# A change to a kernel

A Trainium2 kernel in raw Bass. Each change is traced through the code before it is run; then its result is given, and at the end why.

## The inputs

From the reference program:

~~~python
D_MODEL = 1024
BATCH = 1
SEQ = 256
DEPTH = 1
CHUNK = 64
N_ATTN_HEADS = 8
HEAD_DIM = 64
D_ATTN = N_ATTN_HEADS * HEAD_DIM
D_LRU = D_MODEL - D_ATTN
N_LRU_BLOCKS = 8
LRU_BLOCK = D_LRU // N_LRU_BLOCKS
CONV_WIDTH = 4
LRU_C = 8.0
N_IDX_HEADS = 8
IDX_DIM = 64
TOPK_MAX = 256
Q_BLOCK = 128
NUM_BUCKETS = 32
MAX_DISTANCE = 128
D_FF = 2816
N_MOD = 9
EPS = 1e-6
SPLIT_SIZES = (D_ATTN, D_ATTN, D_ATTN, N_IDX_HEADS * IDX_DIM, IDX_DIM, N_IDX_HEADS, D_LRU, D_LRU)
D_IN = sum(SPLIT_SIZES)
DEPTH_2 = 2
GRID_W = 64
CTX_LEN = 256
N_MIXERS = 3
ROPE_THETA = 10000.0
NEG_INF = -1e30
MLA_V = 64
MLA_HEADS = D_MODEL // MLA_V
MLA_NOPE = 64
MLA_ROPE = 32
MLA_QK = MLA_NOPE + MLA_ROPE
MLA_Q_LORA = 12 * MLA_V
MLA_KV_LORA = 4 * MLA_V
DIFF_HD = 64
DIFF_HEADS = D_MODEL // (2 * DIFF_HD)
DIFF_WIDTH = DIFF_HEADS * 2 * DIFF_HD
SWA_HD = 64
SWA_HEADS = D_MODEL // SWA_HD
SWA_KV_HEADS = 4
SWA_GROUP = SWA_HEADS // SWA_KV_HEADS
WINDOW = 128
PEER_HEADS = 8
PEER_KEYS = 128
def setup_inputs(seed=0):
    out = dict(first_inputs(seed))
    for name, value in second_inputs(seed + 1).items():
        if name != "x":
            out[name + "_2"] = value
    return out
def setup_inputs(seed=0):
    import zlib
    import numpy as np
    out = dict(_drawn_inputs(seed))
    spreads = {}
    factors = {'lru_conv_b': 3.784,
     'lru_b_a': 8.0,
     'lru_b_i': 8.0,
     'ffn2_post_g': 3.282,
     'norm_mix_2': 8.0,
     'norm_ffn_2': 4.815,
     'mla_g_cq_2': 8.0,
     'mla_g_ckv_2': 8.0,
     'mla_g_q_2': 8.0,
     'mla_g_k_2': 8.0,
     'diff_g_q_2': 8.0,
     'diff_g_k_2': 8.0,
     'diff_g_sub_2': 8.0}
    for name, (base, spread) in spreads.items():
        noise = np.random.default_rng([zlib.crc32(name.encode()), seed]).standard_normal(out[name].shape)
        drawn = base * np.exp(spread * noise) if base else spread * noise
        out[name] = jnp.asarray(drawn.astype(out[name].dtype))
    for name, factor in factors.items():
        out[name] = (out[name] * factor).astype(out[name].dtype)
    return out
~~~

## The kernel

This version passes the check below. Parts that the changes do not touch are left out, as marked.

~~~python
from contextlib import ExitStack
import itertools
import numpy as np
import concourse.bass as bass
from concourse import mybir
F32 = mybir.dt.float32
F32R = mybir.dt.float32r
U32 = mybir.dt.uint32
I32 = mybir.dt.int32
ALU = mybir.AluOpType
ACT = mybir.ActivationFunctionType
AX = mybir.AxisListType
P = 128
D = 1024
DT = D // P
SEQ = 256
# ... lines 17 to 19 left out
D_FF = 2816
FT = D_FF // P
HEADS1 = 8
HD = 64
TOPK = 64
CHUNK = 64
MLA_HEADS = 16
MLA_NOPE = 64
MLA_ROPE = 32
MLA_QK = MLA_NOPE + MLA_ROPE
DIFF_HEADS = 8
PEER_HEADS = 8
# ... lines 32 to 37 left out
RING = 4
# ... lines 39 to 44 left out
CHUNKS = [
# ... lines 46 to 61 left out
N_RING = N_CHUNKS - SKIPPED
# ... lines 63 to 76 left out
    at, out = 0, {}
# ... lines 78 to 84 left out
    def __init__(self, sem, base):
        self.sem, self.base = sem, base
    def at(self, n):
        return n + self.base
class Chain:
    def __init__(self, eng, counted):
        self.eng, self.counted, self.n = eng, counted, 0
# ... lines 92 to 104 left out
        self.split = as_parts("arena_split", self.arena, [P, SPLIT])
# ... lines 106 to 133 left out
        self.ps = ctx.enter_context(nc.psum_tensor("ps", [P, 8, 512], F32))
        self.ps_half = self.ps[:].bitcast(mybir.dt.float16)
        self.ident = self.row("ident")
# ... lines 137 to 145 left out
    def count_of(self, name, n):
        base = self.totals.get(name, 0)
        self.totals[name] = base + n
        return Signal(self.sem(name), base)
    def stage(self):
        self.stages += 1
        return self.stages - 1
# ... lines 153 to 156 left out
        at, width = COL_AT[name]
# ... lines 158 to 160 left out
        at, width = ROW_AT[name]
# ... lines 162 to 164 left out
    def room(self, at, *shape, arena=None):
        n = int(np.prod(shape))
        assert at + n <= (2 * HALF_LEN if arena is self.half else ARENA), (at, shape)
        flat = (self.arena if arena is None else arena)[:, at:at + n]
        if len(shape) == 1:
            return flat
        names = "abcde"[:len(shape)]
        return flat.rearrange(f"p ({' '.join(names)}) -> p {' '.join(names)}",
                              **{c: s for c, s in zip(names[1:], shape[1:])})
    def wait_chunk(self, pe, chunk, i=0):
        pe.wait_ge(self.loaded[chunk % RING], i * 16 + 16 * (chunk // RING + 1))
    def tile(self, chunk, t, n=1):
        return self.ring[:, chunk % RING, t * P:(t + n) * P]
# ... lines 178 to 182 left out
    done = peel
# ... lines 184 to 190 left out
def first(f, n):
    return isinstance(f, int) and f < n
def one(i):
    return bass.ds(i, 1) if not isinstance(i, int) else slice(i, i + 1)
PARTS = ((0, 0), (0, 1), (1, 0))
PARTS_BY_TOKENS = ((0, 0), (1, 0), (0, 1))
class SplitWeights:
    def __init__(self, k, g, n, at, bufs=2):
        self.k, self.g, self.n, self.bufs = k, g, n, bufs
        self.ahead = 0
        self.w = k.split_room(at, bufs, 2, TILES * P)
        self.highs = k.count_of("weights_high", n)
        self.used = k.count_of("weights_used", n)
# ... lines 204 to 229 left out
    def tile(self, r, part, t, n=1):
        return self.w[:, r % self.bufs, part, t * P:(t + n) * P]
EARLY = 2
def early_products(pe, ready, w, h, out, shared, chunks=EARLY):
    def tile(c, t):
        for j in range(2):
            for a, b in PARTS:
                mm = pe.matmul(out(c, j), w.tile(c, a, j * DT + t), h[b][:, t, :],
                               start=t == 0 and a == b and (j == 0 or not shared), stop=True, skip_group_check=True)
        return mm
# ... lines 240 to 273 left out
    def __init__(self, k, side, lam):
        self.k, self.s, self.silu, self.lam = k, k.stage(), side.silu, lam
        self.cols_load = k.count_of("cols_load", 16)
        self.load = k.count_of("small_loads", 16)
        self.cond_high = k.count_of("cond_high", 1)
        self.cond_low = k.count_of("cond_low", 1)
        self.pair = k.count_of("pair_sum_ready", 1)
        self.x_load = k.x_load = k.count_of("x_loads", 16)
        self.late = k.late_load = k.count_of("late_loads", 16 * 3)
# ... lines 283 to 310 left out
    def __init__(self, k, setup):
        self.k, self.s, self.setup = k, k.stage(), setup
        self.rows_done = MOD_HEAD // 2
        self.copied = k.count_of("mod_rows_copied", self.rows_done)
        self.turned = k.count_of("mod_turned", self.rows_done)
        self.added = k.count_of("mod_added", self.rows_done)
        self.row = k.room(0, 2, 512)
        self.w = SplitWeights(k, FIRST["mod1"], MOD_HEAD, 6144, bufs=4)
# ... lines 319 to 363 left out
        bias = k.col("b_ada")
# ... lines 365 to 385 left out
        lru = k.lru_w[:].rearrange("p a b c -> p (a b c)")
# ... lines 387 to 396 left out
        self.steps = k.count_of("side_steps", sum(DT * len(c) for g in self.groups for _, _, c in g))
# ... lines 398 to 444 left out
        self.done = 0
# ... lines 446 to 452 left out
        for b, which in blocks:
# ... lines 454 to 467 left out
class SideTurn:
    def __init__(self, side, g, ms, bank, blocks=(), layer=None, column=0):
        self.side, self.g, self.bank, self.blocks, self.layer = side, g, bank, blocks, layer
        self.column = column
        self.which = [i for i, (_, m, _, _) in enumerate(side.totals[g]) if m in ms]
        self.turned = side.k.count_of("side_turned", 1)
        self.added = side.k.count_of("side_added", 1)
        self.gained = side.k.count_of("side_gained", 1)
    def tensor(self, pe):
        side, k = self.side, self.side.k
# ... lines 478 to 485 left out
    def vector(self, dve):
        side, k = self.side, self.side.k
        dve.wait_ge(self.turned.sem, self.turned.at(1))
        for n, i in enumerate(self.which):
            layer, m, cond, _ = side.totals[self.g][i]
            at = slice(m * DT, (m + 1) * DT)
            if layer is None:
                out, bias = k.mod1[:, at], k.col("b_ada", m * DT, DT)
            else:
                out, bias = k.mod2[:, layer, at, cond - 1], k.col("b_ada2", N_MOD2 * layer + m * DT, DT)
            turned = k.ps[:, self.bank, self.column + n * DT:self.column + (n + 1) * DT]
            last = dve.tensor_tensor(out, turned, bias, ALU.add)
# ... lines 498 to 502 left out
def mean_root(k, act, sums_ready, T, width, root_ready, region=None):
    act.wait_ge(sums_ready.sem, sums_ready.at(1))
    act.activation(k.root[:, 0:T], k.ps[:, 0, 0:T], ACT.Sqrt, bias=k.eps[:, 0:1],
                   scale=1.0 / width).then_inc(root_ready.sem, 1)
class Norm(Stage):
    source = None
    split_before = False
    def __init__(self, k, parts, high=None, before=None, after=None, sq=None, late=None):
        self.late = late
        self.sq = k.hT if sq is None else sq
        self.k, self.s, self.parts, self.high, self.before, self.after = k, k.stage(), parts, high, before, after
# ... lines 514 to 526 left out
    def scalar(self, act):
# ... lines 528 to 535 left out
        for turn in (self.before, self.late):
# ... lines 537 to 539 left out
        for t in range(DT):
            for lo, hi, _, shift in self.parts:
# ... lines 542 to 544 left out
                last = act.activation(out[:, t, lo:hi], k.hT[:, t, lo:hi], ACT.Identity, bias=shift[:, t:t + 1])
                if self.high is not None:
                    last.then_inc(self.highs.sem, 1)
                else:
                    last.then_inc(self.written.sem if n < DT * len(self.parts) else k.stage_done, 1)
# ... lines 550 to 555 left out
        for turn in (self.late, self.after):
            if turn:
                turn.tensor(pe)
    def vector(self, dve):
        k = self.k
        k.enter(dve, self.s)
        T = self.hi - self.lo
# ... lines 563 to 591 left out
class PostNorm(Stage):
    ahead = source = None
    def __init__(self, k, gain, at, before, after=None):
        self.k, self.s, self.gain, self.before, self.after = k, k.stage(), gain, before, after
        self.y = k.ps[:, 2:6, :].rearrange("p b (two t) -> p (b two) t", two=2)
        self.sq = k.room(at, DT, SEQ)
        self.squares = k.count_of("norm_squares", DT)
        self.sums = k.count_of("norm_sums", 1)
        self.root = k.count_of("norm_root", 1)
        self.inverse = k.count_of("norm_inverse", 1)
        self.scaled = k.count_of("post_scaled", DT)
        self.x_ready = k.count_of("x_ready", DT - 1)
# ... lines 604 to 648 left out
class FeedForward(Stage):
    BANKS = (0, 1, 6, 7)
    def __init__(self, k, name, h, side, group):
        self.k, self.s, self.h, self.side, self.group = k, k.stage(), h, side, group
        self.w = SplitWeights(k, FIRST[name + "_up"], FT + FT // 2, 0)
        self.act = k.split_room(8192 + 2048, 2, FT, SEQ)
        at = 10240 + 2 * FT * SEQ
        self.silu = k.room(at, 2, SEQ)
        self.raw = k.room(at + 2 * SEQ, 2, SEQ)
        self.silu_ready = k.count_of("ffn_silu", FT)
        self.hidden = k.count_of("ffn_hidden", FT)
        self.high = k.count_of("ffn_hidden_high", FT)
        self.low = k.count_of("ffn_hidden_low", FT)
    def wait_output(self, eng):
        eng.wait_ge(self.w.used.sem, self.w.used.at(FT + FT // 2))
    def tensor(self, pe):
# ... lines 665 to 667 left out
        def up(f, r, i):
# ... lines 669 to 673 left out
            for j in range(2):
                n = 0
                for t in range(DT):
                    for a, b in PARTS:
                        mm = pe.matmul(k.ps[:, self.BANKS[r % 4], j * SEQ:(j + 1) * SEQ], w.tile(r, a, j * DT + t),
                                       self.h[b][:, t, :], start=n == 0, stop=n == 3 * DT - 1)
                        n += 1
            mm.then_inc(w.used.sem, 1)
        def down(c, r, i):
            w.wait(pe, c + FT)
            for j in range(2):
                pe.wait_ge(self.low.sem, c * 2 + self.low.at(j + 1))
                for t in range(DT):
                    for a, b in PARTS:
                        mm = pe.matmul(k.ps[:, 2 + t // 2, (t % 2) * SEQ:(t % 2 + 1) * SEQ], w.tile(r + FT, a, j * DT + t),
                                       self.act[:, b, one(c * 2 + j), :].rearrange("p a t -> p (a t)"),
                                       start=first(c, 1) and j == 0 and t % 2 == 0 and a == b, stop=True,
                                       skip_group_check=True)
            mm.then_inc(w.used.sem, 1)
        each_chunk(pe, FT, up)
        each_chunk(pe, FT // 2, down, peel=1)
    def scalar(self, act):
        k, w = self.k, self.w
        k.enter(act, self.s)
        def high(f, r):
            act.wait_ge(self.hidden.sem, f + self.hidden.at(1))
            act.activation(self.act[:, 0, one(f), :].rearrange("p a t -> p (a t)"), self.raw[:, r % 2, :], ACT.Copy)\
# ... lines 701 to 741 left out
        each_chunk(dve, FT, up, peel=FT)
# ... lines 743 to 748 left out
class Projections(Stage):
    ORDER = (7, 8, 6, 4, 5, 9, 10, 0, 1, 2, 3)
    CHUNKS = len(ORDER)
    def __init__(self, k, h, index, lru):
        self.k, self.s, self.h, self.index, self.lru = k, k.stage(), h, index, lru
        self.w = SplitWeights(k, FIRST["w_in"], self.CHUNKS + 2, k.mix.scratch)
        self.proj, self.v = k.mix.proj, k.mix.v
        self.copied = k.count_of("proj_copied", self.CHUNKS + 1)
    def wait_bank(self, pe):
        pe.wait_ge(self.lru.acts.sem, self.lru.acts.at(2))
    def tensor(self, pe):
        k, w = self.k, self.w
        early_products(pe, self.ready, w, self.h, lambda c, j: k.ps[:, c, j * SEQ:(j + 1) * SEQ], shared=True)
        for c in range(EARLY, self.CHUNKS):
            w.wait(pe, c)
            pe.wait_ge(self.copied.sem, self.copied.at(c - 1))
# ... lines 765 to 772 left out
            if 4 <= c < 8:
                pe.wait_ge(self.copied.sem, self.copied.at(c))
# ... lines 775 to 790 left out
    def scalar(self, act):
        k, w = self.k, self.w
        k.enter(act, self.s)
        act.dma_start(k.mix.bias, k.io["rel_table"]).then_inc(k.bias_ready.sem, 16)
        act.wait_ge(self.ready.after.turned.sem, self.ready.after.turned.at(1))
        act.dma_start(k.lru_w[:], k.io["lru_w"]).then_inc(k.late_load.sem, 16)
        for c in range(self.CHUNKS):
            w.wait_used(act, c)
            w.high(act, c + 2, c + 2)
            act.activation(self.proj[:, 2 * c:2 * c + 2, :].rearrange("p a t -> p (a t)"), k.ps[:, c % 2, :],
                           ACT.Copy).then_inc(self.copied.sem, 1)
            if c == 2:
                self.lru.exponential(act)
            elif 4 <= c < 8:
                self.index.relus_of(act, c - 4)
            elif c == 8:
                self.lru.sigmoids(act, 0)
            elif c == 9:
                self.lru.sigmoids(act, 1)
            elif c == 10:
                self.lru.gelu(act)
        w.wait_used(act, self.CHUNKS + 1)
        act.activation(self.v, k.ps[:, 2:4, :], ACT.Copy).then_inc(self.copied.sem, 1)
        self.lru.decays(act)
    def vector(self, dve):
        k, w, index, lru = self.k, self.w, self.index, self.lru
# ... lines 817 to 819 left out
        for c in range(EARLY, self.CHUNKS + 2):
            w.low(dve, c, c)
            if c in (3, 4):
                dve.wait_ge(self.copied.sem, self.copied.at(c - 2))
# ... lines 824 to 842 left out
class MixRoom:
    def __init__(self, k):
        self.proj = k.room(0, 22, SEQ)
        self.v = k.room(5632, 2, 512)
        self.mergedT = k.room(6656, DT, SEQ)
        self.scratch = 8704
        self.bias = k.room(18944, 2, HEADS1, SEQ)
        self.xl, self.ki, self.wi, self.qi, self.gl, self.q, self.kk = 0, 4, 5, 6, 10, 14, 18
class Recurrence:
    def __init__(self, k):
        self.k = k
        m, at = k.mix, 23040
# ... lines 855 to 857 left out
        self.dve_chain = k.count_of("lru_dve_chain", 200)
        self.conv = k.count_of("lru_conv", 1)
        self.gates = k.count_of("lru_gates", 1)
        self.steps = k.count_of("lru_steps", 10)
# ... lines 862 to 866 left out
        chain = self.chain = Chain(dve, self.dve_chain)
# ... lines 868 to 870 left out
    def exponential(self, act):
        act.wait_ge(self.steps.sem, self.steps.at(1))
        act.activation(self.sp[:, 3, :], self.sp[:, 1, :], ACT.Exp).then_inc(self.acts.sem, 1)
# ... lines 874 to 890 left out
        sp, chain = self.sp, self.chain
# ... lines 892 to 914 left out
    def sigmoids(self, act, g):
# ... lines 916 to 918 left out
        out, bias = self.t["ri"[g]], ("b_a", "b_i")[g]
        for c in range(4):
            last = act.activation(out[:, c, :], k.ps[:, 4 + 2 * g + c // 2, (c % 2) * SEQ:(c % 2 + 1) * SEQ], ACT.Sigmoid,
                                  bias=k.col(bias, c, 1))
        if g:
            last.then_inc(self.acts.sem, 1)
    def gelu(self, act):
        act.activation(self.t["gelu"], self.gl, ACT.Gelu_apprx_tanh).then_inc(self.acts.sem, 1)
    def scale_gates(self, dve):
        t, sp = self.t, self.sp
        dve.wait_ge(self.acts.sem, self.acts.at(2))
        for c in range(4):
            last = dve.tensor_scalar(t["r"][:, c, :], t["r"][:, c, :], sp[:, 9, c:c + 1], None, ALU.mult)
        last.then_inc(self.steps.sem, 1)
        self.chain(dve.tensor_tensor(t["i"], t["i"], t["xc"], ALU.mult))
    def decays(self, act):
# ... lines 935 to 937 left out
        act.activation(t["a"], t["r"], ACT.Exp).then_inc(self.acts.sem, 1)
    def vector(self, dve, step):
        t, chain = self.t, self.chain
# ... lines 941 to 969 left out
    def roots(self, act):
        k = self.k
        act.wait_ge(self.sums.sem, self.sums.at(1))
        act.activation(k.root[:, 0:SEQ], k.ps[:, 7, 0:SEQ], ACT.Sqrt, bias=k.eps[:, 0:1],
                       scale=1.0 / 512).then_inc(self.acts.sem, 1)
# ... lines 975 to 981 left out
class Indexer:
    def __init__(self, k):
        self.k = k
        at = 6656
# ... lines 986 to 989 left out
        self.turned = k.count_of("index_weights_turned", 1)
        self.scores = k.count_of("index_scores", 16)
        self.relus = k.count_of("index_relus", 16)
        self.added = k.count_of("index_added", 17)
        self.dve_chain = k.count_of("index_dve_chain", 100)
    def place(self, u):
        return u // 4 % 2, u % 4 + u // 8 * 4
    def turn(self, pe):
# ... lines 998 to 1000 left out
        mm.then_inc(self.turned.sem, 1)
    def products(self, pe, group):
        k, m = self.k, self.k.mix
        for u in range(4 * group, 4 * group + 4):
# ... lines 1005 to 1008 left out
            pe.matmul(k.ps[:, 4 + u % 4, 0:SEQ], m.proj[half, m.qi + h // 2, q * P:(q + 1) * P], m.proj[half, m.ki, :],
                      start=True, stop=True).then_inc(self.scores.sem, 1)
    def relus_of(self, act, group):
        k = self.k
        for u in range(4 * group, 4 * group + 4):
            act.wait_ge(self.scores.sem, self.scores.at(u + 1))
            if u >= 4:
                act.wait_ge(self.added.sem, self.added.at(u - 2))
            act.activation(self.relu[:, u % 4, :], k.ps[:, 4 + u % 4, 0:SEQ], ACT.Relu,
                           scale=HD ** -0.5).then_inc(self.relus.sem, 1)
    def begin(self, dve):
        self.chain = Chain(dve, self.dve_chain)
    def add(self, dve, group):
        k = self.k
        if group == 0:
            dve.wait_ge(self.turned.sem, self.turned.at(1))
# ... lines 1025 to 1037 left out
        chain = self.chain
# ... lines 1039 to 1047 left out
    def mask(self, dve):
        k, m, chain = self.k, self.k.mix, self.chain
# ... lines 1050 to 1052 left out
        for q in range(2):
            dve.tensor_tensor(m.bias[:, q, :, :], m.bias[:, q, :, :],
                              self.score[:, q, :].unsqueeze(1).to_broadcast([P, HEADS1, SEQ]), ALU.add)
class Unit:
    def __init__(self, q, keys, values, out, bias=None, weight=None, head=None, scale=None):
        self.scale = scale
        self.q, self.keys, self.values, self.out = q, keys, values, out
        self.bias, self.weight, self.head = bias, weight, head
        self.n = 128 * len(values)
        self.width = values[0].shape[-1]
class Attention(Stage):
    def __init__(self, k, units, at, scale=None, turn=None, turned=None, beside=None, side=None, paired=False):
        self.paired = paired
        self.beside, self.side = beside, side
        self.k, self.s, self.units, self.scale, self.turn, self.buf = k, k.stage(), units, scale, turn, turned
        n, heads = len(units), len(turn or ())
        self.probs = k.room(at, 2, 512)
        self.probsT = k.room(at + 1024, 2, 512)
        self.logits = k.room(at + 3584, 3, SEQ) if units[0].bias is not None else None
        self.nmax = k.small[:, 86:89]
        self.total = k.small[:, 80:84]
        self.share = k.small[:, 84:86]
        self.scores = k.count_of("attn_scores", n)
        self.max = k.count_of("attn_max", n)
        self.exps = k.count_of("attn_exps", n)
        self.turns = k.count_of("attn_probs_turned", n)
        self.copies = k.count_of("attn_probs_copied", n)
        self.values = k.count_of("attn_values", n)
        self.outs = k.count_of("attn_outs", n)
        self.dve_chain = k.count_of("attn_dve_chain", n + sum(u.bias is not None for u in units)
                                  + sum(u.weight is not None for u in units)
                                  + sum(u.scale is not None for u in units))
        self.head_turned = k.count_of("attn_head_turned", 2 * heads)
        self.head_copied = k.count_of("attn_head_copied", 2 * heads)
        if paired:
            self.banks, self.results = ((0, 1, 4, 6), (5,)) if turn else ((0, 1, 4, 7), (5, 6))
        else:
            self.banks, self.results = (0, 1, 4), (5, 6)
        self.first_of = {u.head: i for i, u in reversed(list(enumerate(units)))} if turn else {}
    def result(self, u):
        return self.k.ps[:, self.results[u % len(self.results)], 0:self.units[u].width]
    def bank(self, u):
        return self.banks[u % len(self.banks)]
    def turn_head(self, pe, h, j):
# ... lines 1097 to 1100 left out
        for t, src in enumerate(self.turn[h][j]):
            mm = pe.transpose(k.ps[0:d, 7, t * P:(t + 1) * P], src, k.ident)
        mm.then_inc(self.head_turned.sem, 1)
    def copy_head(self, act, h, j):
        k = self.k
        if h >= 2:
            act.wait_ge(self.scores.sem, self.scores.at(self.first_of[h - 1]))
        act.wait_ge(self.head_turned.sem, self.head_turned.at(2 * h + j + 1))
        d = self.turn[h][j][0].shape[-1]
        w = P * len(self.turn[h][j])
        act.activation(self.buf[0:d, h % 2, j, 0:w], k.ps[0:d, 7, 0:w], ACT.Copy).then_inc(self.head_copied.sem, 1)
    def next_head(self, u):
        x = self.units[u]
        j = u - self.first_of[x.head] if self.turn else 2
        return [(x.head + 1, j)] if j < 2 and x.head + 1 < len(self.turn) else []
    def tensor(self, pe):
        k, units = self.k, self.units
        self.source.wait_bank(pe)
        if self.side:
            self.side.tensor(pe)
        k.enter(pe, self.s)
        def score(u, n):
            last = units[u + n - 1]
            for i in range(u, u + n):
                if self.turn and self.first_of[units[i].head] == i:
                    pe.wait_ge(self.head_copied.sem, self.head_copied.at(2 * units[i].head + 2))
            if u + n > len(self.banks):
                done = self.exps if last.bias is None else self.max
                pe.wait_ge(done.sem, done.at(u + n - len(self.banks)))
            for i in range(u, u + n):
                x = units[i]
                pe.matmul(k.ps[:, self.bank(i), 0:x.n], x.q, x.keys, start=True, stop=True).then_inc(self.scores.sem, 1)
        def turn(u):
            x = units[u]
            pe.wait_ge(self.exps.sem, self.exps.at(u + 1))
            if u >= 2:
                pe.wait_ge(self.copies.sem, self.copies.at(u - 1))
            for j in range(x.n // P):
                mm = pe.transpose(k.ps[:, 2 + u % 2, j * P:(j + 1) * P], self.probs[:, u % 2, j * P:(j + 1) * P], k.ident)
            mm.then_inc(self.turns.sem, 1)
        def value(u):
            x = units[u]
            pe.wait_ge(self.copies.sem, self.copies.at(u + 1))
# ... lines 1144 to 1148 left out
            mm.then_inc(self.values.sem, 1)
# ... lines 1150 to 1153 left out
        for step in range(-3, n):
# ... lines 1155 to 1167 left out
    def scalar(self, act):
# ... lines 1169 to 1174 left out
            for h, j in self.next_head(ahead):
                self.copy_head(act, h, j)
        for u, x in enumerate(self.units):
            act.wait_ge(self.max.sem, self.max.at(u + 1))
            if u >= 2:
                act.wait_ge(self.turns.sem, self.turns.at(u - 1))
            if u >= 4:
                act.wait_ge(self.outs.sem, self.outs.at(u - 3))
            src = k.ps[:, self.bank(u), 0:x.n] if x.bias is None else self.logits[:, u % 3, :]
            act.activation(self.probs[:, u % 2, 0:x.n], src, ACT.Exp, bias=self.nmax[:, u % 3:u % 3 + 1],
                           scale=1.0 if x.scale is None else x.scale,
                           accum_out=self.total[:, u % 4:u % 4 + 1]).then_inc(self.exps.sem, 1)
            for h, j in self.next_head(u + 2) if u + 2 < len(self.units) else ():
                self.copy_head(act, h, j)
            if self.beside:
                self.beside.scalar(act, u)
    def vector(self, dve):
        k, units = self.k, self.units
        k.enter(dve, self.s)
        chain = Chain(dve, self.dve_chain)
        if self.side and self.turn:
            self.side.vector(dve)
        def row_max(u):
            x = units[u]
            dve.wait_ge(self.scores.sem, self.scores.at(u + 1))
            if u >= 3:
                dve.wait_ge(self.exps.sem, self.exps.at(u - 2))
            src = k.ps[:, self.bank(u), 0:x.n]
            if x.bias is not None:
                chain(dve.scalar_tensor_tensor(self.logits[:, u % 3, :], src, self.scale, x.bias, ALU.mult, ALU.add))
                src = self.logits[:, u % 3, :]
            nmax = self.nmax[:, u % 3:u % 3 + 1]
            ins = dve.tensor_reduce(nmax, src, AX.X, ALU.max, negate=True)
            if x.scale is not None:
                chain(ins)
                ins = dve.tensor_tensor(nmax, nmax, x.scale, ALU.mult)
            ins.then_inc(self.max.sem, 1)
        def copy(u):
            x = units[u]
            dve.wait_ge(self.turns.sem, self.turns.at(u + 1))
            if u >= 2:
                dve.wait_ge(self.values.sem, self.values.at(u - 1))
            dve.tensor_copy(self.probsT[:, u % 2, 0:x.n], k.ps[:, 2 + u % 2, 0:x.n]).then_inc(self.copies.sem, 1)
        def out(u):
            x = units[u]
            share = self.share[:, u % 2:u % 2 + 1]
            chain(dve.reciprocal(share, self.total[:, u % 4:u % 4 + 1]))
            dve.wait_ge(self.values.sem, self.values.at(u + 1))
# ... lines 1223 to 1231 left out
        for step in range(-3, n):
# ... lines 1233 to 1244 left out
def mix_attention(k, lru, side):
    m = k.mix
    units = []
    m.attn = k.room(m.scratch + 2560, 2, 512)
    for pair, q, odd in itertools.product(range(HEADS1 // 2), range(2), range(2)):
            h, half = 2 * pair + odd, slice(64 * odd, 64 * odd + 64)
            units.append(Unit(m.proj[half, m.q + h // 2, q * P:(q + 1) * P], m.proj[half, m.kk + h // 2, :],
                              [m.v[:, j, h * HD:(h + 1) * HD] for j in range(2)],
                              m.attn[:, q, h * HD:(h + 1) * HD], bias=m.bias[:, q, h, :]))
    return Attention(k, units, m.scratch, scale=HD ** -0.5, beside=lru, side=side, paired=True)
class TurnNormed(Stage):
    def __init__(self, k, lru):
        self.k, self.s, self.lru = k, k.stage(), lru
        self.moved = k.count_of("turn_moved", 1)
        self.sq = k.room(k.mix.scratch, 2, 512)
        self.ms, self.root, self.inv = (k.small[:, a:a + 2] for a in (90, 92, 94))
        self.squares = k.count_of("turn_squares", 3)
        self.scaled = k.count_of("turn_scaled", 3)
        self.turned = k.count_of("turn_turned", 1)
    def scalar(self, act):
# ... lines 1265 to 1270 left out
        act.activation(self.root, self.ms, ACT.Sqrt, bias=k.eps[:, 0:1], scale=1.0 / 512).then_inc(self.squares.sem, 1)
        self.lru.roots(act)
        act.wait_ge(self.turned.sem, self.turned.at(1))
        for c in range(4):
            last = act.activation(m.mergedT[:, c, :], k.ps[:, c, 0:SEQ], ACT.Copy, scale=k.col("attn_g", c, 1))
        last.then_inc(self.moved.sem, 1)
# ... lines 1277 to 1287 left out
    def tensor(self, pe):
# ... lines 1289 to 1294 left out
        mm.then_inc(self.turned.sem, 1)
class OutProduct(Stage):
    def __init__(self, k, name, a):
        self.k, self.s, self.g, self.a = k, k.stage(), FIRST[name], a
# ... lines 1299 to 1315 left out
class Store(Stage):
    def __init__(self, k, columns=SEQ):
        self.k, self.s, self.columns = k, k.stage(), columns
        self.stored = k.count_of("output_stored", 16)
# ... lines 1320 to 1324 left out
class TokenProduct(Stage):
    def __init__(self, k, name, n_k, tiles, lhs, out, at=None, norm=None, steps={}, norm_rows={}, chain=None):
        self.norm, self.steps, self.norm_rows = norm, steps, norm_rows
        self.chain = chain or (norm and norm.chain)
        self.k, self.s, self.g, self.n_k, self.tiles = k, k.stage(), FIRST[name], n_k, tiles
        self.lhs, self.out, self.chunks = lhs, out, dict(CHUNKS)[name]
        self.w = SplitWeights(k, self.g, self.chunks, at) if at is not None else None
        self.even = [sum(t % 2 == 0 for ts in tiles[:n + 1] for t in ts) for n in range(len(tiles))]
        self.odd = [sum(t % 2 for ts in tiles[:n + 1] for t in ts) for n in range(len(tiles))]
        self.act_copied = k.count_of("rows_act_copied", self.even[-1])
        self.dve_copied = k.count_of("rows_dve_copied", self.odd[-1])
# ... lines 1336 to 1342 left out
        for at, (n, t) in enumerate(quads):
# ... lines 1344 to 1362 left out
    def copies(self, eng, odd, split, step):
        k, done = self.k, 0
        for n, tiles in enumerate(self.tiles):
            last = ((n + 1) * self.n_k - 1) // 4
            if self.w:
# ... lines 1368 to 1371 left out
                self.w.wait_used(eng, last)
            else:
                step(n)
                eng.wait_ge(k.chunk_products, self.g + last + 1)
            for tile in tiles:
                if tile % 2 == odd:
                    out = self.out(n, tile)
                    src = self.k.ps[:, 4 * (n % 2) + tile, :]
                    if len(out.shape) == 3:
                        src = src.rearrange("p (h d) -> p h d", d=out.shape[-1])
                    yield out, src
    def scalar(self, act):
# ... lines 1384 to 1393 left out
        for out, src in self.copies(act, 0, lambda c: self.w.high(act, c, c), step):
            act.activation(out, src, ACT.Copy).then_inc(self.act_copied.sem, 1)
    def vector(self, dve):
        self.k.enter(dve, self.s)
        chain = Chain(dve, self.chain) if self.norm else None
# ... lines 1399 to 1408 left out
        for out, src in self.copies(dve, 1, lambda c: self.w.low(dve, c, c), step):
            dve.tensor_copy(out, src).then_inc(self.dve_copied.sem, 1)
        self.finish(dve, (self.act_copied, self.even[-1]), (self.dve_copied, self.odd[-1]))
class Latent(Stage):
    def __init__(self, k, latent, rope, side, gate):
        self.gate = gate
        self.k, self.s, self.g, self.side = k, k.stage(), FIRST["mla_down"], side
        self.latent, self.rope = latent, rope
        self.products = k.count_of("mla_rope_products", 1)
        self.copied = k.count_of("mla_latent_copied", 5)
    def tensor(self, pe):
# ... lines 1420 to 1435 left out
        for c in range(EARLY, 4):
            k.wait_chunk(pe, self.g + c)
            for j in range(2):
                if c == 3:
                    waited = (self.copied, 3) if j else (self.gate.added, 1)
# ... lines 1441 to 1473 left out
class LatentNorm(Stage):
    def __init__(self, k, latent, sq, high, low):
        self.k, self.s, self.latent, self.sq, self.high, self.low = k, k.stage(), latent, sq, high, low
        self.normed = k.count_of("latent_normed", DT)
        self.highs = k.count_of("latent_highs", 6)
        self.parts = ((0, 6, "g_cq"), (6, 8, "g_ckv"))
        self.squares = k.count_of("norm_squares", DT)
        self.sums = k.count_of("norm_sums", 2)
        self.root = k.count_of("norm_root", 2)
        self.inverse = k.count_of("norm_inverse", 2)
        self.roots = (k.root, k.rstd)
        self.written = k.count_of("latent_written", 6)
# ... lines 1486 to 1491 left out
    def scalar(self, act):
        k = self.k
        for j, (lo, hi, _) in enumerate(self.parts):
            act.wait_ge(self.sums.sem, self.sums.at(j + 1))
            act.activation(self.roots[j][:], k.ps[:, j, :], ACT.Sqrt, bias=k.eps[:, 0:1],
                           scale=1.0 / (P * (hi - lo))).then_inc(self.root.sem, 1)
# ... lines 1498 to 1528 left out
    def __init__(self, k, jobs, tmp_at, inside=None, side=None):
        self.k, self.jobs, self.tmp_at, self.side = k, jobs, tmp_at, side
        self.s = None if inside else k.stage()
        self.squared = k.count_of("head_squares", len(jobs))
        self.summed = k.count_of("head_summed", len(jobs))
        self.rooted = k.count_of("head_roots", len(jobs))
        self.chain = k.count_of(f"head_chain{inside or self.s}", 60)
        self.stats = []
        for j, (x, *_) in enumerate(jobs):
            n = x.shape[1] * x.shape[2]
            self.stats.append(k.small[:, 96 + 64 * j:96 + 64 * j + n])
# ... lines 1540 to 1589 left out
        chain = Chain(dve, self.chain)
# ... lines 1591 to 1599 left out
        self.k, self.q, self.keys, self.rope, self.tables = k, q, keys, rope, tables
# ... lines 1601 to 1640 left out
        at = 64 * (j - 2)
# ... lines 1642 to 1675 left out
    def __init__(self, k, a, high, low):
        self.k, self.s, self.a, self.high, self.low = k, k.stage(), a, high, low
        self.turned = k.count_of("tokens_turned", DT)
        self.highs = k.count_of("turn_highs", DT)
        self.lows = k.count_of("turn_lows", DT - 1)
# ... lines 1681 to 1712 left out
class GatedProduct(Stage):
    def __init__(self, k, name, a, at, parts, side=None):
        self.k, self.s, self.a, self.parts, self.side = k, k.stage(), a, parts, side
        self.w = SplitWeights(k, FIRST[name], 4, at)
        self.x_ready = k.count_of("x_ready", DT - 1)
# ... lines 1718 to 1723 left out
    def tensor(self, pe):
        k, w = self.k, self.w
        T = self.a[0].shape[2]
# ... lines 1727 to 1758 left out
    def __init__(self, k):
        self.k = k
        self.chained = k.count_of("lambda_chain", 2)
        self.exps = k.count_of("lambda_exps", 1)
        self.tmp = k.small[:, 256:384]
        self.sums = k.small[:, 384:386]
    def sums_of(self, dve):
        chain = Chain(dve, self.chained)
# ... lines 1767 to 1777 left out
    q, keys = k.room(0, 4, MLA_HEADS, MLA_QK), k.room(6144, 4, MLA_HEADS, MLA_QK)
# ... lines 1779 to 1802 left out
    turned = k.room(22528, 2, 2, 512)
    out = k.room(16384, 4, D)
    units = []
# ... lines 1806 to 1813 left out
    stages.append(Attention(k, units, 20480, turn=heads, turned=turned, side=peer_gain))
# ... lines 1815 to 1820 left out
    q, keys, v = k.room(0, 2, 16, HD), k.room(2048, 4, 16, HD), k.room(6144, 4, D)
    out, turned = k.room(14336, 2, DIFF_HEADS, 2 * HD), k.room(16384, 2, 2, 512)
# ... lines 1823 to 1836 left out
    units = []
# ... lines 1838 to 1846 left out
    stages.append(Attention(k, units, 18432, turn=heads, turned=turned, paired=True))
# ... lines 1848 to 1853 left out
    def __init__(self, k, l, T, h, queries):
        self.k, self.s, self.T, self.h, self.q = k, k.stage(), T, h, queries
        self.w = SplitWeights(k, FIRST[f"peer{l}_q"], 8, 16384)
        self.l, self.kept = l, k.count_of("x_kept", 16)
        self.copied = k.count_of("peer_q_copied", 8)
# ... lines 1859 to 1893 left out
    def __init__(self, k, l, n, high, queries, scores):
        self.k, self.s, self.g, self.n, self.q, self.scores = k, k.stage(), FIRST[f"peer{l}_keys"], n, queries, scores
        self.products = k.count_of("peer_scores", n)
        self.copied = k.count_of("peer_scores_copied", n)
        self.high, self.moved = high, k.count_of("peer_high_moved", 1)
# ... lines 1899 to 1942 left out
    def __init__(self, k, l, T, half):
        self.k, self.s, self.l, self.T = k, k.stage(), l, T
        self.g, self.pairs = FIRST[f"peer{l}_{half}"], P // 2
        self.acts, self.gates = k.acts_dram[l], k.gates_dram[l]
        self.from_token = 0 if l else GATHERED
# ... lines 1948 to 1974 left out
        self.buffer, self.before, last, uses = [], [], {}, {}
# ... lines 1976 to 1985 left out
        self.turned = k.count_of("own_turned", 1)
# ... lines 1987 to 2044 left out
        dve.scalar_tensor_tensor(row, row, 1.0, self.own, ALU.mult, ALU.mult, accum_out=self.dots[:, s:s + 1])\
# ... lines 2046 to 2070 left out
        self.scores = scores
        at = iter(np.cumsum([at + n * HC * P, 256, 256, 256, 2048, 128, 128, 128, 128, 128, 128, 2048, 512, 512, 512]).tolist())
# ... lines 2073 to 2091 left out
        self.chain = k.count_of(f"peer_chain{l}", 200)
        self.shifted = k.count_of("peer_shifted", 1)
        self.exps = k.count_of("peer_exps", 1)
        self.routed = k.count_of("peer_routed", 1)
        self.turns = k.count_of("peer_turned", 1)
# ... lines 2097 to 2103 left out
        self.copied = k.count_of("gate_copied", lots)
# ... lines 2105 to 2107 left out
    def walk(self, eng, body, between=None, lots=None, after=None):
# ... lines 2109 to 2124 left out
        def body(c, f, i, step, halves=(0, 1)):
# ... lines 2126 to 2140 left out
        each = PIECES // self.block_pairs
        def lots(c, f, i, step, halves=(0, 1)):
# ... lines 2143 to 2161 left out
        def body(c, f, i, step, halves=(0, 1)):
# ... lines 2163 to 2342 left out
    def __init__(self, k, values, hidden):
        self.k, self.hidden = k, hidden
        rooms = [15872 + D * i for i in range(3)] + [23552, 24576]
        self.buffers = [k.room(at, D) for at in rooms]
        self.n = len(rooms)
        self.total = k.hT[:, 0:4, SEQ:BOTH]
        self.rows = k.io["weights"].rearrange("k p (two n) -> (k p two) n", two=2)
        self.first = FIRST_CHUNK["peer0_v"] * P * 2 * D
        self.landed = [k.count_of(f"v_row_landed{b}", 16 * len(range(b, PAIRS, self.n))) for b in range(self.n)]
        self.added = k.count_of("rows_added", PAIRS)
        self.issued = self.taken = 0
# ... lines 2354 to 2500 left out
    def __init__(self, k, parts, gathered):
        self.k, self.s, self.parts = k, k.stage(), parts
        self.gathered, self.turned = gathered, k.count_of("gathered_turned", 1)
        self.x_ready = k.count_of("x_ready", DT - 1)
# ... lines 2505 to 2525 left out
    def __init__(self, k, gate, at):
        self.k, self.s, self.gate = k, k.stage(), gate
        self.rows = k.room(at, 2, D)
        self.act_copied = k.count_of("peer_rows_act", 2)
        self.dve_copied = k.count_of("peer_rows_dve", 2)
        self.turned = k.count_of("peer_rows_turned", DT)
# ... lines 2532 to 2556 left out
def peer_stages(k, l, side=None, gate=None):
    T = BOTH if l == 0 else SEQ
# ... lines 2559 to 2787 left out
def kernel(**inputs):
# ... lines 2789 to 2793 left out
    io = {n: nc.dram_tensor(f"in_{n}", v.shape, F32, kind="ExternalInput").ap() for n, v in arrays.items()}
    io["out"] = nc.dram_tensor("out", (P, DT, SEQ), F32, kind="ExternalOutput").ap()
# ... lines 2796 to 2799 left out
~~~

## The check

Each version is built for the chip and then run in the instruction-level simulator with its race detector on. The run must end, and the outputs must be finite and agree with the reference within bounds. A version can fail by a data race, a semaphore race, a deadlock, NaN or inf, wrong values, a read of memory that it has not written, or a refusal by the build. The simulator fills memory that was never written with NaN and refuses most reads of bytes that still belong to an earlier tile.

## Change 1, to the kernel above

~~~diff
--- before.py
+++ after.py
@@ -684,11 +684,12 @@
             for j in range(2):
                 pe.wait_ge(self.low.sem, c * 2 + self.low.at(j + 1))
                 for t in range(DT):
-                    for a, b in PARTS:
-                        mm = pe.matmul(k.ps[:, 2 + t // 2, (t % 2) * SEQ:(t % 2 + 1) * SEQ], w.tile(r + FT, a, j * DT + t),
-                                       self.act[:, b, one(c * 2 + j), :].rearrange("p a t -> p (a t)"),
-                                       start=first(c, 1) and j == 0 and t % 2 == 0 and a == b, stop=True,
-                                       skip_group_check=True)
+                    out = k.ps[:, 2 + t // 2, (t % 2) * SEQ:(t % 2 + 1) * SEQ]
+                    pe.matmul(out, w.tile(r + FT, 1, j * DT + t), self.act[:, 0, one(c * 2 + j), :].rearrange("p a t -> p (a t)"),
+                              start=first(c, 1) and j == 0 and t % 2 == 0, stop=True, skip_group_check=True)
+                    mm = pe.matmul(out.unsqueeze(1).to_broadcast([P, 2, SEQ]), w.tile(r + FT, 0, j * DT + t),
+                                   self.act[:, :, one(c * 2 + j), :].rearrange("p b a t -> p b (a t)"),
+                                   start=False, stop=True, skip_group_check=True)
             mm.then_inc(w.used.sem, 1)
         each_chunk(pe, FT, up)
         each_chunk(pe, FT // 2, down, peel=1)
~~~

### Trace

1. The diff has one hunk, in `FeedForward.tensor`, function `down`. Three matmuls per (j, t), over `PARTS = ((0, 0), (0, 1), (1, 0))`, become two. The first uses weight part 1 (low) against `self.act[:, 0, ...]`, N = 256, and holds the `start` condition. The second uses weight part 0 (high) against both parts of `self.act`, moving shape [P, 2, 256], with an output of `out.unsqueeze(1).to_broadcast([P, 2, SEQ])`: step 0, count 2, over 256 columns of banks 2 to 5. Semaphores, chunk indices and waits are unchanged.

2. Names and shapes. `self.act = k.split_room(8192 + 2048, 2, FT, SEQ)` is indexed as [P, part, f, t]. `self.act[:, :, one(c*2+j), :]` has shape [P, 2, 1, 256]. The rearrange "p b a t -> p b (a t)" gives [P, 2, 256], with a step of FT*SEQ = 22*256 = 5632 elements between the parts, inside one partition. That step is below the 32768 which the Trainium skill's SBUF page reports as failing a 16-bit field. The grouped axis a has size 1, so the grouping is legal also when c is a register value and `one` returns `bass.ds(i, 1)`.

3. Size of the second matmul. The moving operand is 2*256 = 512 columns, equal to the moving maximum of 128x512. The output names 512 elements but only 256 distinct columns, 1 KiB, inside one 2 KiB bank: for t = 0 bank 2 columns 0..255, for t = 1 bank 2 columns 256..511, for t = 7 bank 5 columns 256..511. No bank is crossed.

4. Is the sum the same? Old: high*high + high*low + low*high. New: w part 1 * act part 0, then w part 0 * act part 0 plus w part 0 * act part 1. The same three products arise, provided that a repeated output address accumulates within one matmul. The PSUM page of the Trainium skill states the rule element by element: with flags 0, where the bit is set, the output element is added. By the time column 0 of the second half arrives, 256 columns have streamed since column 0 of the first half. The page does not treat a zero step in a matmul's output. The DMA page's warning about a destination that names an element twice concerns DMA, not TensorE. Accumulation at the PSUM address for each streamed column is what the rule describes.

5. First trip, flags. With c = 0, `each_chunk(pe, FT // 2, down, peel=1)` peels an integer c, so `first(c, 1)` is True. At j = 0, t = 0 the first matmul has start=True, clears bank 2's bits and overwrites columns 0..255. The second matmul, start=False, finds the bits set and adds both halves. At t = 1 start is False; columns 256..511 have clear bits from the clear at t = 0, so the first matmul overwrites and sets them, and the second then adds. This matters: the N = 256 matmul without repetition goes first, so the repeated write never meets clear bits. At t = 2 bank 3 is cleared in the same way, and so on to t = 7. At j = 1 all bits are set and both matmuls add.

6. Middle and last trips. For c = 5, `first` is False on either an integer or a register, and both matmuls add onto all columns. For c = 10, f = 20 and 21, in range of FT = 22. `w.tile(r + FT, ...)` has r replaced in part only; its parts 0 and 1 were both used before, under `w.wait(pe, c + FT)`.

7. Waits. Does the joint read of act parts 0 and 1 need more than the old reads? The line `pe.wait_ge(self.low.sem, c * 2 + self.low.at(j + 1))` stands before the t loop and is the only wait for act, and the old first t already read part 1 under it. The old order also read part 0 under this same wait. Low of f depends on high of f in the split; the line computing low is left out, but the set of bytes read after the wait is unchanged.

8. The increment. `mm.then_inc(w.used.sem, 1)` hangs on the last second matmul, t = 7, j = 1. Matmuls complete in program order, by the TensorE page, so the increment covers the whole chunk, the low weight reads included. The count per chunk stays 1, to a total of 11 for down. `mm` is assigned in every trip.

9. Legality of the operands. `out` is a [P, 256] slice; `unsqueeze(1).to_broadcast` is the form `mask` uses on an SBUF input. Here it serves as an output. The partition dim still steps one row; the later dim steps 0, which `step_elem` can hold. `skip_group_check=True` remains. Stationary is 128x128, contraction 128. Could the builder refuse the stride-0 output? No printed rule forbids it.

10. Weighing. The products, flags, waits and increments agree, and rounding order differs slightly only. The riskiest access is the output that names each column twice; the first matmul, which sets the bits for the same `out`, together with per-element accumulation closes it. The remaining risk is that a simulator adds a repeated column once only (wrong values), or that the build refuses it. The forecast is a pass.

Verdict before the run: it passes the check (chance of passing: 69 in 100).

### Result

The version was refused by the build.

~~~text
AssertionError: Matmult output 0 (ps): the access pattern [[4096, 128], [0, 2], [1, 256]] ([step, count] pairs, steps in elements) names some elements more than once. No semaphore wait can go between two writes of one instruction, and bass does not define which of them stays (an accumulating DMA loses additions). Name each element once, or split the instruction into several, each waiting for the one before to complete.
  line 2701, in _: stage.tensor(pe)
  line 695, in tensor: each_chunk(pe, FT // 2, down, peel=1)
  line 181, in each_chunk: body(f, f, 0)
  line 690, in down: mm = pe.matmul(out.unsqueeze(1).to_broadcast([P, 2, SEQ]), w.tile(r + FT, 0, j * DT + t),
~~~

## Why change 1 failed

Another version passed the same check. Against the failing version (the hunks that bear on the fault; 9 others are left out):

~~~diff
--- before.py
+++ after.py
@@ -684,12 +684,11 @@
             for j in range(2):
                 pe.wait_ge(self.low.sem, c * 2 + self.low.at(j + 1))
                 for t in range(DT):
-                    out = k.ps[:, 2 + t // 2, (t % 2) * SEQ:(t % 2 + 1) * SEQ]
-                    pe.matmul(out, w.tile(r + FT, 1, j * DT + t), self.act[:, 0, one(c * 2 + j), :].rearrange("p a t -> p (a t)"),
-                              start=first(c, 1) and j == 0 and t % 2 == 0, stop=True, skip_group_check=True)
-                    mm = pe.matmul(out.unsqueeze(1).to_broadcast([P, 2, SEQ]), w.tile(r + FT, 0, j * DT + t),
-                                   self.act[:, :, one(c * 2 + j), :].rearrange("p b a t -> p b (a t)"),
-                                   start=False, stop=True, skip_group_check=True)
+                    for a, b in PARTS:
+                        mm = pe.matmul(k.ps[:, 2 + t // 2, (t % 2) * SEQ:(t % 2 + 1) * SEQ], w.tile(r + FT, a, j * DT + t),
+                                       self.act[:, b, one(c * 2 + j), :].rearrange("p a t -> p (a t)"),
+                                       start=first(c, 1) and j == 0 and t % 2 == 0 and a == b, stop=True,
+                                       skip_group_check=True)
             mm.then_inc(w.used.sem, 1)
         each_chunk(pe, FT, up)
         each_chunk(pe, FT // 2, down, peel=1)
~~~

The cause is the output operand of the second matmul, `out.unsqueeze(1).to_broadcast([P, 2, SEQ])`. `out` is a [128, 256] slice of `k.ps`, whose partition row is 8*512 = 4096 elements. The broadcast inserts a dim of step 0 and count 2, which gives exactly the pattern in the message: `[[4096, 128], [0, 2], [1, 256]]`. It lists 512 elements per partition but only 256 distinct ones, so each is named twice.

The rule that decides the case comes from the message: an instruction's output must name each element once, because no semaphore wait can go between two writes of one instruction. The DMA page states a like rule for DMA destinations. The assertion arises at the first trip, in the peeled call `body(f, f, 0)`, while `stage.tensor(pe)` is being built.

The repair's printed hunk puts back `for a, b in PARTS:` with a plain 256-column output. The two products with weight part 0 then come from two matmuls, each naming every column once, and the partial sums are added from one matmul to the next, with `start` set only on the first matmul into each bank. That removes the repeated output and does not merely silence the check.

On a chip. The build refuses this version, so no program exists and nothing reaches a chip.

The trace in hindsight. Step 9 went wrong. It asked "Could the builder refuse the stride-0 output?" and closed it with "No printed rule forbids it", so a supposed absence of a rule served as proof. The broadcast in `mask` that it cited is an input, each element of which is read `HEADS1` = 8 times and never written.

Step 4 had already met the matter: it set the DMA page's warning aside as concerning "DMA, not TensorE", and then took per-element accumulation within one matmul from a page of which the step itself says that it "does not treat a zero step in a matmul's output". Step 5's argument that the bits are already set holds, but its claim that the second matmul "adds both halves" rests on the same assumption.

The printed diff line with `to_broadcast` on the output, beside the DMA page's reason that no wait can go between two writes of one DMA, showed the doubt before the run. Step 10 did name a build refusal as a remaining risk, yet ranked it below a pass, after holding the doubled output closed by the same unsupported per-element accumulation. The recount of shapes, banks and the 5632-element step in steps 2 and 3 holds.

To carry over. When a change folds several accumulating matmuls into one by broadcasting the output, write out the output's [step, count] pairs: a step of 0 with a count above 1 names elements twice, and this build refuses it. A broadcast on an input is no precedent for one on an output.
